# A change to a kernel

A Trainium2 kernel in raw Bass. Each change is traced through the code before it is run; then its result is given, and at the end why.

## The inputs

From the reference program:

~~~python
D_MODEL = 1024
BATCH = 1
SEQ = 512
DEPTH = 2
GRID_W = 64
CTX_LEN = 256
D_MIX = D_MODEL
BRANCH_W = D_MIX // 2
A_HEADS = 8
A_QK = BRANCH_W // (2 * A_HEADS)
A_V = 2 * A_QK
CONV_W = 3
C_HEADS = 8
C_HEAD_DIM = BRANCH_W // C_HEADS
NA_KH = 8
NA_KW = 16
D_GROUPS = 8
D_GROUP_W = BRANCH_W // D_GROUPS
Q_BLOCK = 128
ROPE_BASE = 10000.0
EPS = 1e-6
N_EVEN = (DEPTH + 1) // 2
N_ODD = DEPTH // 2
EVEN_IN = 8 * BRANCH_W
ODD_IN = 6 * BRANCH_W
DEPTH_2 = 1
SSD_HEADS = 8
SSD_HEAD_DIM = 64
SSD_D = SSD_HEADS * SSD_HEAD_DIM
SSD_GROUPS = 2
SSD_STATE = 128
SSD_CONV = 4
SSD_CHUNK = 128
SSD_CONV_DIM = SSD_D + 2 * SSD_GROUPS * SSD_STATE
SSD_COLS = SSD_D + SSD_CONV_DIM + SSD_HEADS
RWKV_HEADS = 8
RWKV_HEAD_DIM = 64
RWKV_D = RWKV_HEADS * RWKV_HEAD_DIM
DECAY_LORA = 64
AAA_LORA = 64
GATE_LORA = 128
RWKV_COLS = 3 * RWKV_D + DECAY_LORA + AAA_LORA + GATE_LORA
RWKV_GN_EPS = 64e-5
D_MIX_2 = SSD_D + RWKV_D
D_IN = SSD_COLS + RWKV_COLS
D_FF = 2816
FFN_CONV = 3
NORM_EPS = 1e-6
def setup_inputs(seed=0):
    out = dict(first_inputs(seed))
    for name, value in second_inputs(seed + 1).items():
        if name != "x":
            out[name + "_2"] = value
    return out
def setup_inputs(seed=0):
    import zlib
    import numpy as np
    out = dict(_drawn_inputs(seed))
    spreads = {}
    factors = {'lam_a': 8.0,
     'rpb_c': 6.343,
     'ssd_conv_b_2': 3.525,
     'ssd_d_2': 3.027,
     'rwkv_w2_2': 8.0,
     'rwkv_a0_2': 4.118,
     'rwkv_k_k_2': 3.667,
     'rwkv_k_a_2': 2.803,
     'rwkv_ln_w_2': 3.634,
     'rwkv_ln_b_2': 8.0,
     'ffn_conv_b_2': 3.793}
    for name, (base, spread) in spreads.items():
        noise = np.random.default_rng([zlib.crc32(name.encode()), seed]).standard_normal(out[name].shape)
        drawn = base * np.exp(spread * noise) if base else spread * noise
        out[name] = __import__('jax').numpy.asarray(drawn.astype(out[name].dtype))
    for name, factor in factors.items():
        out[name] = (out[name] * factor).astype(out[name].dtype)
    return out
~~~

## The kernel

This version passes the check below. Parts that the changes do not touch are left out, as marked.

~~~python
import math
from contextlib import ExitStack
import concourse.bass as bass
import numpy as np
from concourse import mybir
F32 = mybir.dt.float32
F32R = mybir.dt.float32r
ALU = mybir.AluOpType
ACT = mybir.ActivationFunctionType
AX = mybir.AxisListType
P = 128
D = 1024
KD = D // P
S = 512
L = 256
TX = S // P
# ... lines 17 to 20 left out
FT = BW // P
EPS = 1e-6
BANK = 512
# ... lines 24 to 37 left out
RWKV_GN_EPS = 64e-5
# ... lines 39 to 41 left out
    def __init__(self, eng, sem, base=0):
        self.eng, self.sem, self.base, self.n = eng, sem, base, 0
# ... lines 44 to 47 left out
    def link(self, instruction):
        self.inc(instruction)
        self.eng.wait_ge(self.sem, self.base + self.n)
# ... lines 51 to 54 left out
        self.tok = self.at(f"{name}_token_parts", [P, 2, KD, tokens], F32R, self.tok_at)
# ... lines 56 to 58 left out
    def semaphore(self, name):
        handle = self.nc.alloc_semaphore(name)
        self.stage_semaphores.append(handle)
        return handle
# ... lines 63 to 70 left out
def bank(env, b, width=BANK, at=0):
    return env.PS[:, b * BANK + at : b * BANK + at + width]
CW = 256
PASSES = ((0, 0), (0, 1), (1, 0))
class Region:
    def __init__(self, env, prefix, offset):
        self.env, self.prefix, self.offset = env, prefix, offset
# ... lines 78 to 82 left out
    def __init__(self, env, name, source, chunks, parts, ahead=False):
        self.env, self.nc, self.source, self.chunks, self.parts = env, env.nc, source, chunks, parts
        self.hi_done, self.lo_done = env.semaphore(name + "_weights_hi"), env.semaphore(name + "_weights_lo")
# ... lines 86 to 110 left out
    def hi(self, act, i, s, freed=None):
        act.wait_ge(self.env.raw_in[s], self.base[s] + 16 + 16 * i)
        if freed is not None:
            act.wait_ge(*freed)
        self.nc.scalar.copy(self.slot(2 * i + s, s)[:, 0], self.env.raw[s][:]).then_inc(self.hi_done, 1)
    def lo(self, pool, c, s):
        pool.wait_ge(self.hi_done, c + 1)
        parts = self.slot(c, s)
        self.nc.gpsimd.tensor_tensor(parts[:, 1], self.env.raw[s][:], parts[:, 0].bitcast(F32), ALU.subtract).then_inc(
            self.lo_done, 1)
# ... lines 121 to 126 left out
    def transposed(self, s, f, out, tokens, cols=P):
        env = self.env
# ... lines 129 to 137 left out
        env = self.env
        for n, (wp, tp) in enumerate(PASSES):
# ... lines 140 to 148 left out
    wide = [env.at(f"{name}_half{i}", [P, 2, KD, BANK], F32R, offset) for i, offset in enumerate(offsets)]
# ... lines 150 to 155 left out
    done = {unit: n + 1 for n, unit in enumerate(half_tiles)}
    lead_chunks, lead_tokens = lead
    sem = lambda n: env.semaphore(f"{name}_{n}")
    mix_hi, mix_lo, product, squared, based, root_ready, gated, added = (
        sem("mix_hi"), sem("mix_lo"), sem("product"), sem("squared"), sem("based"), sem("root"), sem("gated"), sem("added"))
    resquared, reroot, inverse, scaled, turned, affine_done, hi_done, lo_done, step = (
        sem("resquared"), sem("reroot"), sem("inverse"), sem("scaled"), sem("turned"), sem("affine"), sem("hi_done"), sem("lo_done"),
        sem("step"))
    ss = junk[:, D + 2 * P : D + 2 * P + 4 * tiles].rearrange("p (t x) -> p t x", x=4)
    y, diag = junk[:, 0:D], [junk[:, D + j * P : D + (j + 1) * P] for j in range(2)]
    out = lambda i, h=0, n=2: env.PS[:, (2 * (i % 2) + h) * BANK : (2 * (i % 2) + h + n) * BANK]
    back = lambda i: env.PS[:, (4 + 2 * (i % 2)) * BANK : (6 + 2 * (i % 2)) * BANK].rearrange("p (k t) -> p k t", t=P)
    cols = lambda i: slice(jobs[i][2] * P, (jobs[i][2] + 1) * P)
    part = lambda p, i: env.tok[:, p, :, cols(i)]
# ... lines 170 to 172 left out
        def _(sp):
            for s in range(2):
                sp.wait_ge(ring.lo_done, ring.chunks - 1 + s)
                sp.dma_start(env.raw[s][:], next_ring.source[s]).then_inc(env.raw_in[s], 16)
        @block.gpsimd
        def _(pool):
            for c in range(2, ring.chunks):
                ring.lo(pool, c, c % 2)
            for s in range(2):
                next_ring.lo(pool, s, s)
# ... lines 183 to 187 left out
            def square(i, h):
                if done[i, h] > 1:
                    act.wait_ge(squared, done[i, h] - 1)
                act.wait_ge(product, done[i, h])
                nc.scalar.activation(
                    y[:, h * BANK : (h + 1) * BANK], out(i, h, 1), ACT.Square, scale=D**-0.5, accum_out=ss[:, i, h : h + 1]).then_inc(squared, 1)
            def root(i):
                act.wait_ge(squared, done[i, 1])
                act.wait_ge(based, i + 1)
                nc.scalar.activation(ss[:, i, 1:2], ss[:, i, 1:2], ACT.Sqrt, bias=ss[:, i, 0:1]).then_inc(root_ready, 1)
# ... lines 198 to 207 left out
            def hi(i):
                act.wait_ge(affine_done, i + 1)
                nc.scalar.copy(part(0, i), back(i)).then_inc(hi_done, 1)
# ... lines 211 to 249 left out
            def turn(i):
                x, t = jobs[i][0:2]
                pe.wait_ge(scaled, i + 1)
                if i >= 2:
                    pe.wait_ge(lo_done, i - 1)
                for k in range(KD):
                    m = nc.tensor.matmul(back(i)[:, k, :], x[:, t, k * P : (k + 1) * P], diag[i % 2], start=True, stop=True)
                m.then_inc(turned, 1)
# ... lines 258 to 292 left out
            def invert(i):
                q = ss[:, i, 2:3]
                dve.wait_ge(reroot, i + 1)
                nc.vector.reciprocal(q, q).then_inc(inverse, 1)
            def affine(i):
                gain, shift = jobs[i][4:]
                dve.wait_ge(turned, i + 1)
                m = nc.vector.tensor_tensor(back(i), back(i), wide_column(gain), ALU.mult)
                if shift is not None:
                    st.link(m)
                    m = nc.vector.tensor_tensor(back(i), back(i), wide_column(shift), ALU.add)
                m.then_inc(affine_done, 1)
            def lo(i):
                dve.wait_ge(affine_done, i + 1)
                dve.wait_ge(hi_done, i + 1)
                nc.vector.tensor_tensor(part(1, i), back(i), part(0, i).bitcast(F32), ALU.subtract).then_inc(lo_done, 1)
# ... lines 309 to 342 left out
        rows = mod_row[:, (first + 2 * i) * MW : (first + 2 * i + 2) * MW].rearrange("p (c x) -> p c x", x=MW)
# ... lines 344 to 353 left out
        sem = lambda n: env.semaphore("front_" + n)
        sb = lambda n, shape: ctx.enter_context(nc.sbuf_tensor("front_" + n, shape, F32))
        cond, npre = sb("cond", [P, KD, 32]), sb("npre", [P, 2, KD, 2])
        lam, lam_t, lam_s, ss = sb("lam", [P, 4, A_QK]), sb("lam_t", [P, A_QK]), sb("lam_s", [P, 2]), sb("ss", [P, NT])
# ... lines 358 to 368 left out
        tables_in, swap_ready, rope_done, based, conv_step = sem("tables_in"), sem("swap"), sem("rope_done"), sem("based"), sem("conv_step")
# ... lines 370 to 374 left out
        mod_ready, mod_added, cols_ready, affine = sem("mod_ready"), sem("mod_added"), sem("cols_ready"), sem("affine")
        lam_dot, lam_exp, step = sem("lam_dot"), sem("lam_exp"), sem("step")
        squares, mean_ready, root_ready, scaled, turned, raw_even, raw_odd = (
            sem("squares"), sem("mean"), sem("root"), sem("scaled"), sem("turned"), sem("raw_even"), sem("raw_odd"))
        normed, hi_done, lo_pool, lo_dve = sem("normed"), sem("hi_done"), sem("lo_pool"), sem("lo_dve")
# ... lines 380 to 428 left out
                def lo(j):
                    pool.wait_ge(hi_done, j + 1)
                    pool.wait_ge(normed, j + 1)
                    nc.gpsimd.tensor_tensor(job_part(j, 1), job_norm(j), job_part(j, 0).bitcast(F32), ALU.subtract).then_inc(lo_pool, 1)
# ... lines 433 to 620 left out
                def lo(j):
                    dve.wait_ge(hi_done, j + 1)
                    dve.wait_ge(normed, j + 1)
                    nc.vector.tensor_tensor(job_part(j, 1), job_norm(j), job_part(j, 0).bitcast(F32), ALU.subtract).then_inc(lo_dve, 1)
# ... lines 625 to 692 left out
def load_even_head(eng, head, parts, stack, arrived, which=(0, 1)):
    r = head % (P // A_QK)
    rows = slice(r * A_QK, (r + 1) * A_QK)
    for part in which:
# ... lines 697 to 705 left out
        sem = lambda name: env.semaphore("da_" + name)
        sb = lambda name, shape: ctx.enter_context(nc.sbuf_tensor("da_" + name, shape, F32))
        neg_max, sums, recip, ratio = sb("neg_max", [P, 2]), sb("sums", [P, 2, 2]), sb("recip", [P, 8, 2]), sb("ratio", [P, 1])
# ... lines 709 to 713 left out
        max_ready, exp_done, combined, turned = [sem(f"max{m}") for m in range(2)], [sem(f"exp{m}") for m in range(2)], sem("combined"), sem("turned")
# ... lines 715 to 750 left out
                def turn(u):
                    _, _, _, kts = unit(u)
                    pe.wait_ge(combined, u + 3)
                    pe.wait_ge(turned_out, u + 1)
                    for j in range(len(kts)):
                        r = nc.tensor.transpose(env.PS[:, T0 + j * P : T0 + (j + 1) * P], at[u % 2][:, j * P : (j + 1) * P], env.ident[:])
                    r.then_inc(turned, 1)
# ... lines 758 to 796 left out
                def out(u):
                    hh, qt, _, _ = unit(u)
                    act.wait_ge(pv_ready, u + 3)
                    nc.scalar.activation(
                        O[:, qt, hh * A_V : (hh + 1) * A_V],
                        env.PS[:, O0 + (u % 2) * BANK : O0 + (u % 2) * BANK + A_V],
                        ACT.Copy, scale=recip[:, u % 8, 0:1]).then_inc(o_out, 1)
# ... lines 804 to 830 left out
                def weight(u):
                    dve.wait_ge(dve_step, st.base + st.n)
                    st.inc(nc.vector.scalar_tensor_tensor(
                        ratio[:], recip[:, u % 8, 1:2], env.neg_lam[:], sums[:, u % 2, 0:1], ALU.mult, ALU.mult))
# ... lines 835 to 854 left out
    G = NT * A_HEADS
    with ExitStack() as ctx:
        sem = lambda name: env.semaphore("dp_" + name)
        sb = lambda name, shape: ctx.enter_context(nc.sbuf_tensor("dp_" + name, shape, F32))
        ss = sb("ss", [P, G])
        sq = pT[:, E_K * FT : (E_K + 1) * FT].rearrange("p f t -> p (f t)")
        heads = O[:].rearrange("p t (h d) -> p (t h) d", d=A_V)
        step, mean_ready, root_ready, normed, turned, mixed = (
            sem("step"), sem("mean"), sem("root"), sem("normed"), sem("turned"), sem("mixed"))
        with nc.Block() as block:
            @block.sync
            def _(sp):
                ring.load_rest(sp)
            @block.gpsimd
            def _(pool):
                ring.lo(pool, 0, 0)
                pool.wait_ge(normed, 1)
                ring.lo(pool, 1, 1)
# ... lines 873 to 889 left out
            def _(act):
                for s in range(2):
                    ring.hi(act, 0, s)
                act.wait_ge(mean_ready, 1)
                nc.scalar.activation(ss[:], ss[:], ACT.Sqrt).then_inc(root_ready, 1)
            @block.tensor
            def _(pe):
                pe.wait_ge(normed, 1)
                for f in range(FT):
                    for n, tiles in enumerate((range(TX), range(TX, NT))):
                        for j, t in enumerate(tiles):
                            m = nc.tensor.transpose(bank(env, (2 * f + n) % 8, P, j * P), O[:, t, f * P : (f + 1) * P], env.ident[:])
                        m.then_inc(turned, 1)
# ... lines 903 to 908 left out
        pT, vN = sb(layer, "pT", [P, 5 * FT, ST]), sb(layer, "v", [P, NT, BW])
        flat = pT[:].rearrange("p n t -> p (n t)")
        ring = Ring(env, "even", A["w_in_even"], sum(EVEN_CHUNKS) + 2, env.operands("even", ST), ahead=True)
# ... lines 912 to 927 left out
        mix = [pT[:, g * FT : (g + 1) * FT, :] for g in (E_Q, E_Z)]
        env.ring = Ring(env, "odd", A["w_in_odd"], sum(ODD_CHUNKS) + 4, env.chunk_parts("odd"), ahead=True)
        norm = lambda r: (env.gain[:, 1, :, r], env.shift[:, 1, :, r])
# ... lines 931 to 939 left out
        sem = lambda name: env.semaphore("odd_" + name)
# ... lines 941 to 947 left out
            def _(sp):
                ring.load_rest(sp)
                sp.wait_ge(n_ready, 2 * NT + TX)
                for tensor, source in tables:
                    sp.dma_start(tensor, source).then_inc(tables_in, 16)
                sp.wait_ge(tables_in, 16 * len(tables))
            @block.gpsimd
            def _(pool):
                ring.all_lo(pool, 1)
# ... lines 957 to 1009 left out
    rows = slice(r % 2 * C_HD, (r % 2 + 1) * C_HD)
# ... lines 1011 to 1014 left out
    rows = slice(r % 2 * C_HD, (r % 2 + 1) * C_HD)
# ... lines 1016 to 1022 left out
        sem = lambda name: env.semaphore("ff_" + name)
        token_ready, token_out, feat_ready, mixed, gated, scaled = (
            sem("token"), sem("token_out"), sem("feature"), sem("mixed"), sem("gated"), sem("scaled"))
        hi_done, lo_done = sem("hi_done"), sem("lo_done")
# ... lines 1027 to 1052 left out
            def _(pool):
                for s in range(2):
                    ring.lo(pool, s, s)
# ... lines 1056 to 1087 left out
def stage_neighbourhood(env, pT, kT, vN, parts, stacks, bias, scored, ring):
# ... lines 1089 to 1092 left out
    with ExitStack() as ctx:
        sem = lambda name: env.semaphore("na_" + name)
        sb = lambda name, shape: ctx.enter_context(nc.sbuf_tensor("na_" + name, shape, F32))
# ... lines 1096 to 1098 left out
        top, neg_max, sums, recip = sb("top", [P, 2, 2]), sb("neg_max", [P, 2]), sb("sums", [P, 4, 2]), sb("recip", [P, 16])
        more_bias_in, more_stacked = sem("more_bias_in"), [sem(f"more_stacked{h}") for h in range(2)]
        scores_ready, max_ready, exp_done, turned, turned_out = sem("scores"), sem("max"), sem("exp"), sem("turned"), sem("turned_out")
        pv_ready, o_out, dve_step, inverted, spread = sem("pv"), sem("o_out"), sem("step"), sem("inverted"), sem("spread")
# ... lines 1103 to 1106 left out
        cols = lambda t: slice(t * P, (t + 1) * P)
# ... lines 1108 to 1123 left out
            def _(pool):
                for handle in old:
                    pool.sem_clear(handle)
# ... lines 1127 to 1143 left out
                def turn(u):
                    pe.wait_ge(exp_done, u + 1)
                    if u:
                        pe.wait_ge(turned_out, u)
                    for j in range(NT):
                        r = nc.tensor.transpose(env.PS[:, T0 + j * P : T0 + (j + 1) * P], ex[u % 2][:, cols(j)], env.ident[:])
                    r.then_inc(turned, 1)
# ... lines 1151 to 1221 left out
                def out(n):
                    at = O0 + n % 2 * BANK
                    view = pT[:, O_GN * FT + n // TX, cols(n % TX)]
                    dve.wait_ge(pv_ready, n + 1)
                    dve.wait_ge(spread, n + 1)
                    st.link(nc.vector.tensor_tensor(view, env.PS[:, at + P : at + 2 * P], view, ALU.mult))
                    nc.vector.tensor_tensor(view, env.PS[:, at : at + P], view, ALU.mult).then_inc(o_out, 1)
# ... lines 1229 to 1247 left out
def layer_odd(env):
    nc, A = env.nc, env.A
    with ExitStack() as layer:
        sb = lambda name, shape: layer.enter_context(nc.sbuf_tensor("odd_" + name, shape, F32))
        pT = sb("pT", [P, 3 * FT, S])
# ... lines 1253 to 1283 left out
T_XS, T_B, T_C, T_R, T_K, T_V, T_LO, T_GL = 0, 4, 6, 8, 12, 16, 20, 21
RW_TILES = 14
# ... lines 1286 to 1288 left out
TH = TX * SSD_HEADS
HD = 64
MASKED = 1e30
def stage_second(env, ring, pT, mix, pT_at, rest_at, early, dt_consts, loads):
# ... lines 1293 to 1295 left out
    with ExitStack() as ctx:
        sem = lambda name: env.semaphore("sec_" + name)
        sb = lambda name, shape, dtype=F32: ctx.enter_context(nc.sbuf_tensor("sec_" + name, shape, dtype))
# ... lines 1299 to 1329 left out
        with nc.Block() as block:
# ... lines 1331 to 1424 left out
                def turn(t):
                    pe.wait_ge(normed, t + 1)
                    for f in range(FT):
                        m = nc.tensor.transpose(bank(env, 3, P, f * P), y[:, t % 2, f * P : (f + 1) * P], env.ident[:])
                    m.then_inc(turned, 1)
# ... lines 1430 to 1467 left out
            def _(act):
# ... lines 1469 to 1486 left out
                def norm(t):
# ... lines 1488 to 1490 left out
                    for g in range(2):
                        nc.scalar.activation(
                            junk[:, g * 2 * P : (g + 1) * 2 * P], y[:, t % 2, g * 2 * P : (g + 1) * 2 * P], ACT.Square,
                            accum_out=ss[:, t, g : g + 1]).then_inc(squared, 1)
# ... lines 1495 to 1550 left out
            def _(dve):
                st = Steps(dve, step)
                def convolve(f):
                    dve.wait_ge(based, f + 1)
                    for i in range(3):
                        back = 3 - i
# ... lines 1557 to 1605 left out
                def invert(t):
                    dve.wait_ge(root_ready, t + 1)
                    nc.vector.reciprocal(ss[:, t, :], ss[:, t, :]).then_inc(inverse, 1)
                def mixed(t):
# ... lines 1610 to 1655 left out
CHUNKS = S // RW_CHUNK
G_RB, G_N, G_X, G_AK, G_RK, G_B, G_K, G_A, G_V = range(9)
def head_sums(env, out, src, f):
    nc, C2 = env.nc, env.C2
    for j in range(TX):
        m = nc.tensor.matmul(
            out[32 * j : 32 * (j + 1), :], C2["head"][:, f, :], src[:, j * P : (j + 1) * P], start=f == 0, stop=f == FT - 1)
    return m
def head_spread(env, first_bank, values, f):
    nc, C2 = env.nc, env.C2
    for j in range(TX):
        rows = slice(32 * j, 32 * (j + 1))
        m = nc.tensor.matmul(bank(env, first_bank + j, P, f * P), C2["spread"][rows, f, :], values[rows, :], start=True, stop=True)
    return m
def spread_view(env, first_bank, f):
    banks = env.PS[:, first_bank * BANK : (first_bank + TX) * BANK].rearrange("p (j x) -> p j x", x=BANK)
    return banks[:, :, f * P : (f + 1) * P]
def by_tile(v):
    return v.rearrange("p (j x) -> p j x", x=P)
def stage_rwkv_features(env, pT, W, G, quarter):
    nc, C2 = env.nc, env.C2
    with ExitStack() as ctx:
# ... lines 1678 to 1682 left out
        norm = ctx.enter_context(nc.sbuf_tensor("rwf_norm", [P, P], F32))
# ... lines 1684 to 1686 left out
        u_ready, sig_done, a_done, scaled, g_ready, g_out, sq_done = (
            sem("u"), sem("sig"), sem("a_sig"), sem("scaled"), sem("g"), sem("g_out"), sem("sq"))
        sums_ready, norm_out, inverse_ready, spread_ready, kk_ready = sem("sums"), sem("norm_out"), sem("inverse"), sem("spread"), sem("kk")
        cum_ready, exp_done, step, less_ready = sem("cum"), sem("exp"), sem("step"), sem("less")
        a_ready, b_ready, k_ready, rk_ready, ended = sem("a"), sem("b"), sem("k"), sem("rk"), sem("ended")
        turned, turned_out, bonus_ready = sem("turned"), sem("turned_out"), sem("bonus")
        naturals = [(G_V, v), (G_A, k), (G_B, ended_b), (G_K, ended_k)]
        flat = lambda x: x.rearrange("p f t -> p (f t)")
        chunks = lambda x: x.rearrange("p f (c j) -> p (f c) j", j=RW_CHUNK)
        ends = lambda: W["end"][:].rearrange("p f c -> p (f c)").unsqueeze(2).to_broadcast([P, FT * CHUNKS, RW_CHUNK])
        with nc.Block() as block:
# ... lines 1698 to 1775 left out
            def _(dve):
# ... lines 1777 to 1792 left out
                dve.wait_ge(scaled, FT)
# ... lines 1794 to 1804 left out
                nc.vector.tensor_scalar(chunks(k)[:, :, 0:1], chunks(kkn)[:, :, 0:1], -1.0, None, ALU.mult).then_inc(a_ready, 1)
                dve.wait_ge(step, st.n)
                dve.wait_ge(b_ready, 1)
                nc.vector.tensor_tensor(chunks(ended_b), chunks(bT), ends(), ALU.mult).then_inc(ended, 1)
                nc.vector.tensor_tensor(kT, kT, inv, ALU.mult).then_inc(k_ready, 1)
                dve.wait_ge(k_ready, 1)
                nc.vector.tensor_tensor(chunks(ended_k), chunks(kT), ends(), ALU.mult).then_inc(ended, 1)
# ... lines 1812 to 1814 left out
                dve.wait_ge(turned, TX)
                for f in range(FT):
                    st.inc(nc.vector.tensor_tensor(v[:, f, :], bank(env, f), v[:, f, :], ALU.mult))
# ... lines 1818 to 1824 stand in the diff
        sem = lambda name: env.semaphore("rwc_" + name)
        product, masked = sem("product"), sem("masked")
        first, t1_out, second, x_out, flipped, xt_out, xt_done = ([sem(f"{n}{b}") for b in range(2)] for n in (
            "first", "t1_out", "second", "x_out", "flipped", "xt_out", "xt_done"))
# ... lines 1829 to 1834 stand in the diff
        t1, xt = (lambda b: flat(2 * b)), (lambda b: flat(FT + 2 * b))
        turned = lambda b: xt(b).rearrange("p (a c l) -> p a c l", c=2, l=HD)
        cuts = lambda b: t1(b).rearrange("p (c a l) -> p c a l", c=2, l=HD)
        tiles = lambda v: v.rearrange("p (g l) -> p g l", l=HD)
        pairs = lambda v: v.rearrange("p (a h l) -> p a h l", h=2, l=HD)
        home = lambda n, b: G[:, n, 2 * b : 2 * b + 2, :].rearrange("p t c -> p (t c)")
        eye = lambda n: C2["eye"][:].unsqueeze(1).to_broadcast([P, n, HD])
# ... lines 1842 to 1849 left out
        def done(copy, b, h):
            for c in range(2):
                got = two_banks(4 * b + 2)[half(h)].rearrange("p (a c l) -> p a c l", c=2, l=HD)
                copy(pairs(xt(b))[half(c), :, h, :], got[:, :, c, :]).then_inc(xt_done[b], 1)
        with nc.Block() as block:
            @block.tensor
            def _(pe):
                for p in range(PAIRS):
# ... lines 1858 to 1860 left out
                    for f in (2 * q, 2 * q + 1):
                        out = lambda c, h, at, n: env.PS[half(c), (4 * (p % 2) + 2 * (f % 2) + h) * BANK + at : (4 * (p % 2) + 2 * (f % 2) + h) * BANK + at + n]
                        tok = lambda c: slice(t * P + c * HD, t * P + (c + 1) * HD)
# ... lines 1864 to 1959 left out
                for c in range(1, CHUNKS):
                    tok = slice(c * RW_CHUNK, (c + 1) * RW_CHUNK)
# ... lines 1962 to 1973 left out
                    for f in range(FT):
                        for h in range(2):
                            at = (2 + 2 * (t % 2) + h) * BANK + c % 2 * 256 + f * HD
                            m = nc.tensor.matmul(env.PS[half(h), at : at + HD], state[half(h), f, :], pT[half(h), T_R + f, tok], start=True, stop=True)
# ... lines 1978 to 1980 left out
            def _(pool):
                ends = W["end"][:].rearrange("p f c -> p (f c)").unsqueeze(2).to_broadcast([P, FT * CHUNKS, HD])
                diagonal = pT[:, T_K : T_K + FT, :].rearrange("p f (c l) -> p (f c) l", l=HD)
# ... lines 1984 to 1989 stand in the diff
            def _(act):
                for lv in range(LEVELS - 1):
                    for b in range(2):
                        act.wait_ge(flipped[b], lv + 1)
                        nc.scalar.copy(xt(b), two_banks(4 * b + 2)).then_inc(xt_out[b], 1)
# ... lines 1995 to 1997 left out
                def solved(t):
                    act.wait_ge(w_ready, t + 1)
                    for m in range(2):
                        nc.scalar.copy(w_parts[m][:, t, :].rearrange("p (f h l) -> p f h l", h=2, l=HD), by_pair(0, m)).then_inc(w_out, 1)
                def valued(t):
                    act.wait_ge(n_ready, t + 1)
                    nc.scalar.copy(tokens(0, t), by_chunk(6, 0)).then_inc(n_out, 1)
                    out = y[:, :, t * P : (t + 1) * P].rearrange("p f (c l) -> p f c l", l=HD)
                    nc.scalar.copy(out, by_chunk(6, 1)).then_inc(n_out, 1)
                solved(0)
                for t in range(TX):
                    if t + 1 < TX:
                        solved(t + 1)
# ... lines 2011 to 2018 stand in the diff
                ring.prefetch(sp)
                ring.load_rest(sp)
            @block.vector
            def _(dve):
                for p in range(PAIRS):
                    t, q = p // 2, p % 2
                    dve.wait_ge(product, p + 1)
                    out = G[:, G_RB : G_RK + 1, t, q * 256 : (q + 1) * 256].rearrange("p m (b l) -> p m b l", l=HD)
                    got = env.PS[:, 4 * (p % 2) * BANK : (4 * (p % 2) + 4) * BANK].rearrange("p (b x) -> p b x", x=BANK)[:, :, 0 : 5 * HD]
                    nc.vector.tensor_tensor(
                        out, got.rearrange("p b (m l) -> p m b l", l=HD), C2["masks"][:].unsqueeze(2).to_broadcast([P, 5, 4, HD]), ALU.mult).then_inc(masked, 1)
# ... lines 2030 to 2033 left out
                for lv in range(1, LEVELS):
                    for b in range(2):
                        dve.wait_ge(first[b], lv)
                        nc.vector.tensor_tensor(
                            tiles(t1(b)), tiles(two_banks(4 * b)), C2["level"][:, lv, :].unsqueeze(1).to_broadcast([P, 16, HD]), ALU.mult).then_inc(t1_out[b], 1)
# ... lines 2039 to 2046 left out
                dve.wait_ge(spread, 1)
# ... lines 2048 to 2064 left out
                for c in range(1, CHUNKS):
                    if c < CHUNKS - 1:
                        dve.wait_ge(state_ready, c)
                        for h in range(2):
                            new = pT[half(h), 0:FT, c * HD : (c + 1) * HD]
                            got = env.PS[half(h), h * BANK : h * BANK + 256].rearrange("p (f l) -> p f l", l=HD)
                            nc.vector.tensor_tensor(states[(c + 1) % 2][half(h)], got, new, ALU.add).then_inc(state_out, 1)
# ... lines 2072 to 2129 stand in the diff
def stage_ffn_up(env, ring, down_ring, fT, yb, taps, conv_b):
    nc, A = env.nc, env.A
    with ExitStack() as ctx:
        sem = lambda name: env.semaphore("ffu_" + name)
        ready, based, conv_done, gated, product_done, hi_done, lo_done, step = (
            sem("ready"), sem("based"), sem("conv"), sem("gated"), sem("product"), sem("f_hi"), sem("f_lo"), sem("step"))
# ... lines 2136 to 2138 left out
        with nc.Block() as block:
            @block.sync
            def _(sp):
                ring.load_rest(sp)
                ring.prefetch_next(sp, down_ring)
            @block.gpsimd
            def _(pool):
                ring.all_lo(pool, 1)
                for s in range(2):
                    down_ring.lo(pool, s, s)
            @block.tensor
            def _(pe):
                for s in range(2):
                    pe.wait_ge(ring.lo_done, s + 1)
# ... lines 2153 to 2216 left out
def down_tile(env, ring, fT, c, t, by_half=False):
    order = [(r, n, h) for r in range(2) for n in range(3) for h in range(2)]
    for r, n, h in sorted(order, key=lambda x: x[2]) if by_half else order:
        wp, tp = PASSES[n]
# ... lines 2221 to 2227 left out
def stage_ffn_down(env, ring, fT, gate, Y, store):
    nc, A = env.nc, env.A
    with ExitStack() as ctx:
        sem = lambda name: env.semaphore("ffd_" + name)
        ss = ctx.enter_context(nc.sbuf_tensor("ffd_ss", [P, TX, 2], F32))
        multiplied, half_ready, squared, mean_ready, root_ready, updated, half_updated, step = (
# ... lines 2234 to 2237 left out
        cols = lambda h: slice(h * BANK, (h + 1) * BANK)
        with nc.Block() as block:
# ... lines 2240 to 2249 left out
            def _(pool):
                ring.all_lo(pool, 1)
# ... lines 2252 to 2268 left out
            def _(act):
# ... lines 2270 to 2273 left out
                def root(t):
                    act.wait_ge(mean_ready, t + 1)
                    r = ss[:, t, 1:2] if t == LAST else ss[:, t, 0:1]
                    nc.scalar.activation(r, r, ACT.Sqrt, bias=ss[:, t, 0:1] if t == LAST else 0.0).then_inc(root_ready, 1)
# ... lines 2278 to 2318 left out
def layer_second(env):
    nc, A = env.nc, env.A
    with ExitStack() as block2:
        top = nc.sbuf_base
        with ExitStack() as mixers:
            sb = lambda name, shape: mixers.enter_context(nc.sbuf_tensor("mix_" + name, shape, F32))
            post_mix = sb("post_mix", [P, D])
            mix_at = nc.sbuf_base
            mix = sb("mix", [P, KD, S])
# ... lines 2328 to 2338 left out
            stage_second(env, env.ring, pT, mix, pT_at, mix_at + 4 * FT * S, const(EARLY), const(DT), loads)
            region = Region(env, "rw", env.tok_at)
            G, g = region("chunks", [P, 9, TX, BW]), region("g", [P, FT, S])
            quarter = [w[:].rearrange("p k n -> p (k n)").rearrange("p (f t) -> p f t", t=S) for w in env.raw]
            quarter += [G[:, j].rearrange("p t c -> p (t c)").rearrange("p (f t) -> p f t", t=S) for j in range(2)]
            W = {"g": g, "end": sb("end", [P, FT, CHUNKS])}
            stage_rwkv_features(env, pT, W, G, quarter)
# ... lines 2346 to 2359 stand in the diff
        down_ring = Ring(env, "ffd", down, FF_T // 2, env.chunk_parts("ffd"), ahead=True)
        stage_ffn_up(env, env.ring, down_ring, fT, yb, taps, conv_b)
        stage_ffn_down(env, down_ring, fT, post_ffn[:], yb[:].rearrange("p b h t -> p b (h t)"), env.store)
def build_program(nc, A, out):
# ... lines 2364 to 2366 left out
    with ExitStack() as ctx:
        sb = lambda name, shape: ctx.enter_context(nc.sbuf_tensor(name, shape, F32))
        env.PS = ctx.enter_context(nc.psum_tensor("banks", [P, 8 * BANK], F32))
# ... lines 2370 to 2379 left out
        env.raw_in = [ctx.enter_context(nc.semaphore(f"weight_chunk_in{s}")) for s in range(2)]
        env.raw_count = [0, 0]
        env.even_stacked = [ctx.enter_context(nc.semaphore(f"even_stacked{s}")) for s in range(2)]
        env.bias_in = ctx.enter_context(nc.semaphore("na_bias_in"))
        env.odd_stacked = [ctx.enter_context(nc.semaphore(f"odd_stacked{s}")) for s in range(2)]
# ... lines 2385 to 2402 left out
            def _(sp):
                sp.wait_ge(stored, 16 * (TX + 1))
def chunked(w, width=CW):
    K, N = w.shape
    return np.ascontiguousarray(w.reshape(K // P, P, N // width, width).transpose(2, 1, 0, 3))
# ... lines 2408 to 2421 left out
def dft_constants():
# ... lines 2423 to 2426 left out
    scale = 1.0 / np.sqrt(S * C_HD)
# ... lines 2428 to 2454 left out
def second_arrays(I):
# ... lines 2456 to 2465 left out
    for name, key in (("w0", "rwkv_w0"), ("a0", "rwkv_a0"), ("k_k", "rwkv_k_k"), ("k_a", "rwkv_k_a"), ("ssd_norm", "ssd_norm")):
        a["c2_" + name] = columns(I[key + "_2"][0])
    a["c2_lora"] = np.concatenate([I["rwkv_w2_2"][0], I["rwkv_a2_2"][0]])
    a["c2_g2"] = I["rwkv_g2_2"][0]
    same = np.arange(P)[:, None] // HD == np.arange(P) // HD
    a["c2_r_k"] = np.where(same[:, None], I["rwkv_r_k_2"][0].reshape(FT, P).T[:, :, None], np.float32(0))
# ... lines 2472 to 2478 stand in the diff
    a["ffn_up"] = chunked(up)
    a["ffn_taps"] = I["ffn_conv_w_2"][0].reshape(3, 2, FF_T, P).transpose(3, 1, 2, 0)
    a["ffn_conv_b"] = I["ffn_conv_b_2"][0].reshape(2, FF_T, P).transpose(2, 0, 1)
    a["ffn_down"] = I["ffn_w_down_2"][0].reshape(FF_T // 2, 2, P, D).transpose(0, 2, 1, 3)
    return a
def host_arrays(I):
# ... lines 2485 to 2511 left out
def kernel(**inputs):
# ... lines 2513 to 2517 left out
    A = {k[3:]: nc.dram_tensor(k, v.shape, mybir.dt.from_np(v.dtype), kind="ExternalInput").ap() for k, v in arrays.items()}
# ... lines 2519 to 2522 left out
~~~

## The check

Each version is built for the chip and then run in the instruction-level simulator with its race detector on. The run must end, and the outputs must be finite and agree with the reference within bounds. A version can fail by a data race, a semaphore race, a deadlock, NaN or inf, wrong values, a read of memory that it has not written, or a refusal by the build. The simulator fills memory that was never written with NaN and refuses most reads of bytes that still belong to an earlier tile.

## Change 1, to the kernel above

~~~diff
--- before.py
+++ after.py
@@ -1818,7 +1818,169 @@
 TILES4 = ((0, 0), (0, 1), (1, 0), (1, 1))
 DIAGONAL = ((0, 0), (1, 1), (1, 0), (0, 1))
 half = lambda c: slice(c * HD, (c + 1) * HD)
-def stage_rwkv_core(env, pT, W, G, y, ring):
+LATER_TILES = 2, 3
+def mixed_part(env, p, i):
+    return env.tok[:, p, 0:FT, i * P : (i + 1) * P]
+def mixed_lo(env, mixed, i):
+    hi = mixed_part(env, 0, i).bitcast(F32)
+    return env.nc.gpsimd.tensor_tensor(mixed_part(env, 1, i), mixed[:, :, i * P : (i + 1) * P], hi, ALU.subtract)
+def gained(G):
+    return G[:, G_V]
+def ahead_tile(env, wide, i):
+    for k in range(FT):
+        for n, (wp, tp) in enumerate(PASSES):
+            m = env.nc.tensor.matmul(
+                bank(env, 2 * i + 1), env.tok[:, tp, k, i * P : (i + 1) * P], wide[0][:, wp, k, :], start=k == 0 and n == 0, stop=False)
+    return m
+def stage_out_rest(env, x, gate, gain, mix, ring, wide, next_ring, junk):
+    nc = env.nc
+    sem = lambda n: env.semaphore(f"out2_{n}")
+    mix_hi, mix_lo, product, squared, based, root_ready, gated, added = (
+        sem("mix_hi"), sem("mix_lo"), sem("product"), sem("squared"), sem("based"), sem("root"), sem("gated"), sem("added"))
+    resquared, reroot, inverse, scaled, turned, affine_done, hi_done, lo_done, step = (
+        sem("resquared"), sem("reroot"), sem("inverse"), sem("scaled"), sem("turned"), sem("affine"), sem("hi_done"), sem("lo_done"),
+        sem("step"))
+    ss = junk[:, D + 2 * P : D + 2 * P + 4 * TX].rearrange("p (t x) -> p t x", x=4)
+    y, diag = junk[:, 0:D], [junk[:, D + j * P : D + (j + 1) * P] for j in range(2)]
+    out = lambda i: env.PS[:, 2 * i * BANK : (2 * i + 2) * BANK]
+    back = lambda i: out(i).rearrange("p (k t) -> p k t", t=P)
+    cols = lambda i: slice(i * P, (i + 1) * P)
+    part = lambda p, i: env.tok[:, p, :, cols(i)]
+    wide_gain = gain.unsqueeze(2).to_broadcast([P, KD, P])
+    done = lambda i, h: (0 if h else TX) + i + 1
+    with nc.Block() as block:
+        @block.sync
+        def _(sp):
+            for s in range(2):
+                sp.wait_ge(ring.lo_done, ring.chunks - 1 + s)
+                sp.dma_start(env.raw[s][:], next_ring.source[s]).then_inc(env.raw_in[s], 16)
+        @block.gpsimd
+        def _(pool):
+            pool.wait_ge(mix_lo, TX)
+            for c in range(2, ring.chunks):
+                ring.lo(pool, c, c % 2)
+            for s in range(2):
+                next_ring.lo(pool, s, s)
+        @block.scalar
+        def _(act):
+            def square(i, h):
+                n = done(i, h)
+                if n > 1:
+                    act.wait_ge(squared, n - 1)
+                act.wait_ge(product, n)
+                nc.scalar.activation(
+                    y[:, h * BANK : (h + 1) * BANK], bank(env, 2 * i + h), ACT.Square, scale=D**-0.5, accum_out=ss[:, i, h : h + 1]).then_inc(squared, 1)
+            def root(i):
+                act.wait_ge(squared, done(i, 0))
+                act.wait_ge(based, i + 1)
+                nc.scalar.activation(ss[:, i, 1:2], ss[:, i, 1:2], ACT.Sqrt, bias=ss[:, i, 0:1]).then_inc(root_ready, 1)
+            def norm(i):
+                act.wait_ge(added, i + 1)
+                nc.scalar.activation(y, x[:, i, :], ACT.Square, scale=D**-0.5, accum_out=ss[:, i, 2:3]).then_inc(resquared, 1)
+                act.wait_ge(resquared, i + 1)
+                nc.scalar.activation(ss[:, i, 2:3], ss[:, i, 2:3], ACT.Sqrt, bias=env.eps[:]).then_inc(reroot, 1)
+                act.wait_ge(inverse, i + 1)
+                if i >= 2:
+                    act.wait_ge(turned, i - 1)
+                nc.scalar.activation(diag[i % 2], env.ident[:], ACT.Copy, scale=ss[:, i, 2:3]).then_inc(scaled, 1)
+            def hi(i):
+                act.wait_ge(affine_done, i + 1)
+                nc.scalar.copy(part(0, i), back(i)).then_inc(hi_done, 1)
+            for i in range(TX):
+                nc.scalar.copy(env.tok[:, 0, FT:KD, cols(i)], mix[:, :, cols(i)]).then_inc(mix_hi, 1)
+            for i in range(TX):
+                square(i, 1)
+            for s in range(2):
+                next_ring.hi(act, 0, s, (product, TX))
+            for i in range(TX):
+                square(i, 0)
+                root(i)
+                if 2 <= i:
+                    hi(i - 2)
+                norm(i)
+            for i in (TX - 2, TX - 1):
+                hi(i)
+        @block.tensor
+        def _(pe):
+            def turn(i):
+                pe.wait_ge(scaled, i + 1)
+                for k in range(KD):
+                    m = nc.tensor.matmul(back(i)[:, k, :], x[:, i, k * P : (k + 1) * P], diag[i % 2], start=True, stop=True)
+                m.then_inc(turned, 1)
+            for i in range(TX):
+                pe.wait_ge(mix_lo, i + 1)
+                for k in range(FT, KD):
+                    for n, (wp, tp) in enumerate(PASSES):
+                        m = nc.tensor.matmul(
+                            bank(env, 2 * i + 1), env.tok[:, tp, k, cols(i)], wide[0][:, wp, k, :], start=False, stop=k == KD - 1 and n == 2)
+                m.then_inc(product, 1)
+            pe.wait_ge(ring.lo_done, ring.chunks)
+            for i in range(TX):
+                for k in range(KD):
+                    if i >= 2 and k == 2:
+                        turn(i - 2)
+                    for n, (wp, tp) in enumerate(PASSES):
+                        m = nc.tensor.matmul(
+                            bank(env, 2 * i), env.tok[:, tp, k, cols(i)], wide[1][:, wp, k, :], start=k == 0 and n == 0, stop=k == KD - 1 and n == 2)
+                m.then_inc(product, 1)
+            for n in range(4):
+                c, f = n // 2, n % 2
+                if f == 0:
+                    pe.wait_ge(next_ring.lo_done, c + 1)
+                    pe.wait_ge(lo_done, 2)
+                for k in range(KD):
+                    if (n, k) == (0, FT):
+                        turn(TX - 2)
+                    if (n, k) == (2, 2):
+                        turn(TX - 1)
+                    for i, (wp, tp) in enumerate(PASSES):
+                        nc.tensor.matmul(
+                            bank(env, n, LEAD), next_ring.parts[c][:, wp, k, f * P : (f + 1) * P], env.tok[:, tp, k, 0:LEAD],
+                            start=k == 0 and i == 0, stop=k == KD - 1 and i == 2)
+        @block.vector
+        def _(dve):
+            st = Steps(dve, step)
+            def residual(i):
+                r = ss[:, i, 1:2]
+                dve.wait_ge(squared, done(i, 0))
+                nc.vector.tensor_scalar(ss[:, i, 0:1], ss[:, i, 0:1], EPS, None, ALU.add).then_inc(based, 1)
+                dve.wait_ge(root_ready, i + 1)
+                st.link(nc.vector.reciprocal(r, r))
+                nc.vector.scalar_tensor_tensor(out(i), out(i), r, gate, ALU.mult, ALU.mult).then_inc(gated, 1)
+                dve.wait_ge(gated, i + 1)
+                nc.vector.tensor_tensor(x[:, i, :], out(i), x[:, i, :], ALU.add).then_inc(added, 1)
+            def invert(i):
+                q = ss[:, i, 2:3]
+                dve.wait_ge(reroot, i + 1)
+                nc.vector.reciprocal(q, q).then_inc(inverse, 1)
+            def affine(i):
+                dve.wait_ge(turned, i + 1)
+                nc.vector.tensor_tensor(back(i), back(i), wide_gain, ALU.mult).then_inc(affine_done, 1)
+            def lo(i):
+                dve.wait_ge(affine_done, i + 1)
+                dve.wait_ge(hi_done, i + 1)
+                nc.vector.tensor_tensor(part(1, i), back(i), part(0, i).bitcast(F32), ALU.subtract).then_inc(lo_done, 1)
+            for i in range(TX):
+                dve.wait_ge(mix_hi, i + 1)
+                hi = env.tok[:, 0, FT:KD, cols(i)].bitcast(F32)
+                nc.vector.tensor_tensor(env.tok[:, 1, FT:KD, cols(i)], mix[:, :, cols(i)], hi, ALU.subtract).then_inc(mix_lo, 1)
+            residual(0)
+            invert(0)
+            residual(1)
+            invert(1)
+            affine(0)
+            lo(0)
+            residual(2)
+            affine(1)
+            lo(1)
+            invert(2)
+            residual(3)
+            affine(2)
+            lo(2)
+            invert(3)
+            affine(3)
+            lo(3)
+def stage_rwkv_core(env, pT, W, G, mixed, y, ring):
     nc, C2 = env.nc, env.C2
     PAIRS = 2 * TX
     with ExitStack() as ctx:
@@ -1829,6 +1991,7 @@
         w_ready, w_out, qm_ready, qm_out, z_ready, z_out, n_ready, n_out = (
             sem("w"), sem("w_out"), sem("qm"), sem("qm_out"), sem("z"), sem("z_out"), sem("n"), sem("n_out"))
         spread, state_ready, state_out, y_ready, y_out = sem("diag"), sem("state"), sem("state_out"), sem("y"), sem("y_out")
+        mixed_hi = sem("mixed_hi")
         col = lambda h: slice(h * HD, (h + 1) * HD)
         flat = lambda s: pT[:, s : s + 2, :].rearrange("p n t -> p (n t)")
         raw = [w[:].rearrange("p k n -> p (k n)") for w in env.raw]
@@ -1984,6 +2147,9 @@
                 pool.wait_ge(product, PAIRS)
                 pool.wait_ge(x_out[1], 1)
                 nc.gpsimd.tensor_tensor(diagonal, eye(FT * CHUNKS), ends, ALU.mult).then_inc(spread, 1)
+                for i in LATER_TILES:
+                    pool.wait_ge(mixed_hi, i - LATER_TILES[0] + 1)
+                    mixed_lo(env, mixed, i)
                 for s in range(2):
                     ring.lo(pool, s, s)
             @block.scalar
@@ -2011,8 +2177,17 @@
                     if t:
                         valued(t - 1)
                 valued(TX - 1)
+                for i in LATER_TILES:
+                    nc.scalar.copy(mixed_part(env, 0, i), mixed[:, :, i * P : (i + 1) * P]).then_inc(mixed_hi, 1)
                 for s in range(2):
                     ring.hi(act, 0, s)
+                for i in range(LATER_TILES[0]):
+                    nc.scalar.copy(mixed_part(env, 0, i), mixed[:, :, i * P : (i + 1) * P])
+                for f in range(FT):
+                    nc.scalar.activation(gained(G)[:, f, :], W["g"][:, f, :], ACT.Copy, scale=C2["ln_w"][:, f : f + 1])
+                for f in range(FT):
+                    v = pT[:, T_V + f, :]
+                    nc.scalar.activation(v, v, ACT.Identity, bias=C2["ln_b"][:, f : f + 1])
             @block.sync
             def _(sp):
                 sp.wait_ge(z_ready, TX)
@@ -2072,58 +2247,80 @@
                     if c % 2 == 0:
                         output(c // 2 - 1)
                 output(TX - 1)
-def stage_rwkv_post(env, pT, W, G, y, ring):
+def stage_rwkv_post(env, pT, W, G, y, mixed, ring, wide):
     nc, C2 = env.nc, env.C2
     old = env.retired(ring)
     with ExitStack() as ctx:
         sem = lambda name: env.semaphore("rwp_" + name)
-        var = ctx.enter_context(nc.sbuf_tensor("rwp_var", [P, P], F32))
-        mean_ready, centred, squared, sums_ready, var_ready, root_ready, inverse_ready, spread_ready, normed, shifted = (
-            sem("mean"), sem("centred"), sem("squared"), sem("sums"), sem("var"), sem("root"), sem("inverse"), sem("spread"), sem("normed"), sem("shifted"))
-        sq = G[:, G_RB]
+        var, warm = (ctx.enter_context(nc.sbuf_tensor("rwp_" + n, [P, w], F32)) for n, w in (("var", P), ("warm", 1)))
+        mean_ready, centred, squared, sums_ready, var_ready, root_ready, inverse_ready, spread_ready, normed, weighted = (
+            sem("mean"), sem("centred"), sem("squared"), sem("sums"), sem("var"), sem("root"), sem("inverse"), sem("spread"), sem("normed"), sem("weighted"))
+        shifted, mixed_done = sem("shifted"), sem("mixed_done")
+        sq = G[:, G_N]
         with nc.Block() as block:
             @block.tensor
             def _(pe):
                 for f in range(FT):
-                    nc.tensor.matmul(bank(env, f), C2["mean"][:], y[:, f, :], start=True, stop=True).then_inc(mean_ready, 1)
-                pe.wait_ge(centred, 1)
+                    nc.tensor.matmul(bank(env, 2 * f), C2["mean"][:], y[:, f, :], start=True, stop=True).then_inc(mean_ready, 1)
                 for f in range(FT):
                     pe.wait_ge(squared, f + 1)
-                    m = head_sums(env, bank(env, 4, P), sq[:, f, :], f)
+                    m = head_sums(env, bank(env, 0, P), sq[:, f, :], f)
                 m.then_inc(sums_ready, 1)
+                ahead_tile(env, wide, LATER_TILES[0])
                 pe.wait_ge(inverse_ready, 1)
                 for f in range(FT):
-                    head_spread(env, 4, var, f).then_inc(spread_ready, 1)
+                    for j in range(TX):
+                        rows = slice(32 * j, 32 * (j + 1))
+                        m = nc.tensor.matmul(bank(env, 2 * j, P, f * P), C2["spread"][rows, f, :], var[rows, :], start=True, stop=True)
+                m.then_inc(spread_ready, 1)
+                for i in LATER_TILES[1:]:
+                    ahead_tile(env, wide, i)
+                for i in range(LATER_TILES[0]):
+                    pe.wait_ge(mixed_done, i + 1)
+                    ahead_tile(env, wide, i)
             @block.vector
             def _(dve):
                 for f in range(FT):
                     dve.wait_ge(mean_ready, f + 1)
-                    nc.vector.tensor_tensor(y[:, f, :], y[:, f, :], bank(env, f), ALU.subtract).then_inc(centred, 1)
+                    nc.vector.tensor_tensor(y[:, f, :], y[:, f, :], bank(env, 2 * f), ALU.subtract).then_inc(centred, 1)
+                    v = pT[:, T_V + f, :]
+                    nc.vector.tensor_tensor(v, v, W["g"][:, f, :], ALU.mult).then_inc(shifted, 1)
+                def weight(f):
+                    dve.wait_ge(centred, f + 1)
+                    dve.wait_ge(squared, f + 1)
+                    nc.vector.tensor_tensor(y[:, f, :], y[:, f, :], gained(G)[:, f, :], ALU.mult).then_inc(weighted, 1)
+                weight(0)
+                weight(1)
                 dve.wait_ge(sums_ready, 1)
-                nc.vector.tensor_scalar(var[:], bank(env, 4, P), 1.0 / HD, RWKV_GN_EPS, ALU.mult, ALU.add).then_inc(var_ready, 1)
+                nc.vector.tensor_scalar(var[:], bank(env, 0, P), 1.0 / HD, RWKV_GN_EPS, ALU.mult, ALU.add).then_inc(var_ready, 1)
+                weight(2)
                 dve.wait_ge(root_ready, 1)
                 nc.vector.reciprocal(var[:], var[:]).then_inc(inverse_ready, 1)
-                dve.wait_ge(centred, FT)
-                dve.wait_ge(spread_ready, FT)
+                weight(3)
+                dve.wait_ge(spread_ready, 1)
                 for f in range(FT):
-                    nc.vector.scalar_tensor_tensor(
-                        by_tile(y[:, f, :]), by_tile(y[:, f, :]), C2["ln_w"][:, f : f + 1], spread_view(env, 4, f), ALU.mult, ALU.mult).then_inc(normed, 1)
+                    dve.wait_ge(weighted, f + 1)
+                    for j in range(TX):
+                        tile = y[:, f, j * P : (j + 1) * P]
+                        nc.vector.tensor_tensor(tile, tile, bank(env, 2 * j, P, f * P), ALU.mult).then_inc(normed, 1)
+                dve.wait_ge(shifted, FT)
                 for f in range(FT):
-                    dve.wait_ge(normed, f + 1)
-                    nc.vector.scalar_tensor_tensor(
-                        y[:, f, :], y[:, f, :], C2["ln_b"][:, f : f + 1], pT[:, T_V + f, :], ALU.add, ALU.add).then_inc(shifted, 1)
-                for f in range(FT):
-                    dve.wait_ge(shifted, f + 1)
-                    nc.vector.tensor_tensor(y[:, f, :], y[:, f, :], W["g"][:, f, :], ALU.mult)
+                    dve.wait_ge(normed, TX * (f + 1))
+                    nc.vector.tensor_tensor(y[:, f, :], y[:, f, :], pT[:, T_V + f, :], ALU.add)
             @block.scalar
             def _(act):
+                nc.scalar.activation(warm[:], env.eps[:], ACT.Sqrt)
                 for f in range(FT):
                     act.wait_ge(centred, f + 1)
                     nc.scalar.activation(sq[:, f, :], y[:, f, :], ACT.Square).then_inc(squared, 1)
                 act.wait_ge(var_ready, 1)
                 nc.scalar.activation(var[:], var[:], ACT.Sqrt).then_inc(root_ready, 1)
+                for s in range(2):
+                    ring.hi(act, 1, s)
             @block.gpsimd
             def _(pool):
+                for i in range(LATER_TILES[0]):
+                    mixed_lo(env, mixed, i).then_inc(mixed_done, 1)
                 for handle in old:
                     pool.sem_clear(handle)
     env.release(old)
@@ -2346,14 +2543,12 @@
             y = mix[:, FT:KD, :]
             wide, chunks = weight_halves(env, "out2", (env.tok_at + 8 * KD * S, pT_at))
             ring = Ring(env, "out2", A["w_out_2"], D // CW, chunks, ahead=True)
-            stage_rwkv_core(env, pT, W, G, y, ring)
-            stage_rwkv_post(env, pT, W, G, y, ring)
             env.operands("ffn", S)
+            stage_rwkv_core(env, pT, W, G, mix[:, 0:FT, :], y, ring)
+            stage_rwkv_post(env, pT, W, G, y, mix[:, 0:FT, :], ring, wide)
             junk = pT[:, 16:20, :].rearrange("p f t -> p (f t)")
             env.ring = Ring(env, "ffu", A["ffn_up"], FF_T, env.chunk_parts("ffu"), ahead=True)
-            stage_out(
-                env, "out2", [(env.X, TX, 0, post_mix[:], env.pre_ffn[:], None)], [mix[:, 0:FT, :], mix[:, FT:KD, :]],
-                ring, wide, env.ring, (2, LEAD), 2 * TX - 2, junk)
+            stage_out_rest(env, env.X, post_mix[:], env.pre_ffn[:], y, ring, wide, env.ring, junk)
         fT = env.at("ffn_f_parts", [P, 2, FF_T, S], F32R, top)
         yb = env.at("ffn_conv", [P, 2, 2, S], F32, env.tok_at + 8 * KD * S)
         down = A["ffn_down"].rearrange("c p r n -> c p (r n)").rearrange("c p (k n) -> c p k n", n=CW)
@@ -2472,7 +2667,7 @@
     a["c2_dt_bias"], a["c2_a_log"] = np.tile(I["ssd_dt_bias_2"][0], TX), np.tile(I["ssd_a_log_2"][0], TX)
     a["c2_ssd_d"] = np.repeat(I["ssd_d_2"][0], HD)
     a["c2_ln_w"], a["c2_ln_b"] = columns(I["rwkv_ln_w_2"][0]), columns(I["rwkv_ln_b_2"][0])
-    a["w_out_2"] = chunked(I["w_out_2"][0])
+    a["w_out_2"] = chunked(I["w_out_2"][0])[[2, 3, 0, 1]]
     a["pre_mix"], a["pre_ffn"] = columns(I["pre_mix_norm_2"][0]), columns(I["pre_ffn_norm_2"][0])
     a["post_mix"], a["post_ffn"] = I["post_mix_norm_2"][0], I["post_ffn_norm_2"][0]
     up = I["ffn_w_up_2"][0].reshape(D, 2, FF_T, P).transpose(0, 2, 1, 3).reshape(D, 2 * D_FF)
~~~

### Trace

1. The hunks, in order.
 - New `mixed_part`, `mixed_lo`, `gained`, `ahead_tile` address `env.tok`, `G_V`, and banks `2 * i + 1`.
 - New `stage_out_rest` replaces `stage_out`: 17 semaphores `out2_*`, scratch in `junk`, all eight banks.
 - Core: takes `mixed`, adds `mixed_hi`. Pool adds two `mixed_lo`. ACT adds copies, `gained` and the `ln_b` add.
 - Post: banks move to `2 * f`, `sq` to `G_N`; adds `warm`, `weighted`, `mixed_done`, `ahead_tile`, `ring.hi(act, 1, s)`.
 - Layer: `env.operands("ffn", S)` moves before the core.
 - Host: `w_out_2` chunks are reordered `[[2, 3, 0, 1]]`.

2. Overlap of `env.tok` and `G`. Both start at `env.tok_at`. A `G` slab is 4·512 floats, 8 KiB. `env.tok` is [P, 2, 8, 512]: part 0 with k 0..3 is slab 0 (`G_RB`), k 4..7 slab 1 (`G_N`); part 1 is slabs 2 (`G_X`) and 3. `wide[0]` at `env.tok_at + 8 * KD * S` (32 KiB) covers slabs 4..7, and `G_V` is slab 8, so `gained` lies outside both. `sq` in `G_N` misses the k 0..3 halves that `mixed_part` fills.

3. Do the core's new writes destroy slabs still being read? The ACT copies stand after `valued(TX - 1)`, which waits `n_ready` 4. Most PE readers of `G_RB`, `G_X` and `G_V` are left out. The printed tail reads `state` and `pT[..., T_R + f, tok]`, not `G`. Nothing printed conflicts.

4. Pool in the core waits `mixed_hi` 1 and 2 for tiles 2 and 3. ACT raises it in that order, before `ring.hi(act, 0, s)`, so `ring.lo` on Pool can still proceed. The operands are all in SBUF.

5. Post, PSUM. Mean matmuls go to banks 0, 2, 4, 6. `head_sums` overwrites bank 0 after `squared` 1; ACT squares only after `centred` 1, which is DVE's read of bank 0. The removed `pe.wait_ge(centred, 1)` is thus covered. Spread matmuls wait `inverse_ready`, whose chain holds `sums_ready`, `squared` 4 and `centred` 4, so the mean banks are free. Row tile j has its own bank `2 * j`, as the Trainium skill asks of row tiles. `ahead_tile` uses odd banks 5, 7, 1, 3.

6. Post, arithmetic. Core gives `gained` = g·ln_w and v + ln_b; post forms (v + ln_b)·g and y·gained·rstd, then the sum. That equals the removed (norm·ln_w + ln_b + v)·g. `weight(f)` waits `squared` f+1, so ACT has read `y` first. `normed` reaches 4(f+1) per f, matching `TX * (f + 1)`.

7. Weight order. Source chunks 2, 3 now come first, so `wide[0]` holds columns 512..1023. `ahead_tile` writes bank 2i+1, the second half of `out(i)`; `wide[1]` feeds bank 2i. The numbers agree. `ring.hi(act, 1, s)` writes chunks 2 and 3 into `wide[1]`, the first 32 KiB of `pT`, slots 0..15; post uses only `T_V` = 16..19.

8. `stage_out_rest`, first part. ACT raises `mix_hi` to 4, DVE `mix_lo` to 4, PE continues banks 1, 3, 5, 7 with `start=False` and raises `product` to 4. `square(i, 1)` uses done = 1..4. Pool runs `ring.lo` for c = 2, 3 after `mix_lo` 4, with `ring.hi_done` 4 from post. `ring.lo_done` reaches 4, SP loads the next chunks, ACT's `next_ring.hi` waits `product` 4. This part ends.

9. Second part, i = 0 and 1. PE raises `product` to 5 and 6. ACT runs `square(0, 0)` (`squared` 5) and `root(0)`, which waits `based` 1 from DVE `residual(0)`. Then `norm(0)` waits `added` 1 and `inverse` 1, which `residual(0)` and `invert(0)` give. `scaled` is 1. Trip i = 1 is alike: `based` 2, `added` 2, `inverse` 2, `scaled` 2. No `hi` is called, since `if 2 <= i:` is false.

10. PE tile 2 at k = 2 calls `turn(0)`, which waits `scaled` 1 and is met; `turned` becomes 1. Banks 0 and 1 were last read by the add that raised `added`, ahead of `scaled`. `product` then reaches 7.

11. DVE after `invert(1)`: the order printed is `affine(0)`, `lo(0)`, `residual(2)`. `affine(0)` waits `turned` 1, runs, `affine_done` = 1. `lo(0)` runs `dve.wait_ge(hi_done, i + 1)`, needing the stage's own `hi_done` at 1.

12. Who raises that `hi_done`? Only ACT's `hi(i)`: `nc.scalar.copy(part(0, i), back(i)).then_inc(hi_done, 1)`. The increments inside `Ring` go to `self.hi_done`, another semaphore. The first call is `hi(i - 2)` with i = 2.

13. ACT at i = 2: `square(2, 0)` waits `squared` 6 and `product` 7 and runs, giving `squared` 7. Next, before `hi(0)`, comes `root(2)`: `act.wait_ge(squared, done(i, 0))` is met at 7, then `act.wait_ge(based, i + 1)` needs `based` 3.

14. Who raises `based` to 3? Only `residual`, one increment each: `.then_inc(based, 1)`. The third is `residual(2)`, which follows `lo(0)` on DVE. So ACT waits in `root(2)` for `residual(2)`; DVE waits in `lo(0)` for `hi(0)`; and `hi(0)` is behind `root(2)` on ACT.

15. Could another engine break the ring? PE goes on through tile 3 with `turn(1)` on `scaled` 2, then stops at `pe.wait_ge(lo_done, 2)`. It touches neither `based` nor `hi_done`. Pool and SP touch neither. The wait sits in the engine's own stream ahead of the activation, so ACT cannot pass it. The stall does not depend on timing.

16. Weighing. Core and post show no printed fault; a race over left-out readers of `G` is only possible. The cycle of steps 11 to 14 is certain on every schedule: ACT at `based` ≥ 3 with `based` = 2, DVE at `hi_done` ≥ 1 with `hi_done` = 0. The forecast is that the version will stop in `stage_out_rest` and fail as a deadlock.

Verdict before the run: it deadlocks (chance of passing: 3 in 100).

### Result

The version deadlocked.

~~~text
DeadlockException: Deadlock detected!
simulate(): machine quiescent with 51 timeline(s) still parked — deadlock:
  core 0 I-13634: parked on SemWait { wait: SyncWait { sync_type: semaphore, id: 217, ant_name: Some("out2_based"), wait_mode: sem_ge_imm, wait_value: Some(3), wait_reg: None }, receive_overhead_ns: 8 }
  core 0 I-13834: parked on SemWait { wait: SyncWait { sync_type: semaphore, id: 228, ant_name: Some("out2_lo_done"), wait_mode: sem_ge_imm, wait_value: Some(2), wait_reg: None }, receive_overhead_ns: 29 }
[cut]
~~~

## Trying a fix

Steps 11 to 14 found it: `out2_based` at 3 is ACT's `root(2)`; `out2_lo_done` at 2 is PE, blocked downstream. The same slip recurs: `lo(1)` precedes `invert(2)` and `residual(3)`, `lo(2)` precedes `invert(3)`. DVE must follow ACT's order: `residual(i)`, `lo(i - 2)`, `invert(i)`.

~~~diff
--- before.py
+++ after.py
@@ -1970,13 +1970,13 @@
             invert(1)
             affine(0)
+            residual(2)
             lo(0)
-            residual(2)
+            invert(2)
             affine(1)
+            residual(3)
             lo(1)
-            invert(2)
-            residual(3)
+            invert(3)
             affine(2)
             lo(2)
-            invert(3)
             affine(3)
             lo(3)
~~~

`residual(2)` frees `root(2)`, so `hi(0)` frees `lo(0)`, and `invert(2)` lets `norm(2)` finish; tile 3 repeats this. `lo_done` 2 then frees PE for `turn(2)` and `turn(3)`. Counts and waits stay the same, and the moved calls touch different tiles, banks and columns of `ss`. A race or wrong value hidden behind the stop, likely in left-out readers of `G` or in the lead matmuls, remains the main risk. Chance of passing: 85 in 100.

The patched version passed the check.

The run confirms the new order in the simulator; the patched version was not run on a chip. The patch cures the fault: each wait and count remains. On DVE, `lo(0)` now follows `residual(2)`, `affine(1)` and `lo(1)` follow `invert(2)`, `lo(1)` also follows `residual(3)`, and `affine(2)` and `lo(2)` follow `invert(3)`. "DVE must follow ACT's order" is too strong: the `hi` calls in ACT's loop are another place to mend. The later inversions that the try names were never run apart.

## Why change 1 failed

Each queue issues in order, so a wait can never be met when its producer stands behind a wait that needs, directly or through other queues, an instruction behind the first wait. This must hold of no trip. The rule comes from the code's waits. Before the change `stage_out` did this work; its order is left out, and that version passed.

The Trainium skill's page "Debugging Trainium Hangs" lists unsatisfiable semaphore waits as a cause of hangs, so a chip would hang too (not run).

The trace in hindsight. The forecast was right. Steps 11 to 14 decided it, and they hold: `lo(0)` before `residual(2)` on DVE, `root(2)` before `hi(0)` on ACT. Recounted, `based` is 2, `hi_done` 0, `squared` 7, and `product` reaches 8 after tile 3. Step 15's stop of PE at `lo_done` 2 appears in the message. The printed part of the message does not show DVE's wait for `hi_done`; that wait follows from the printed code.

The trace stopped at the first cycle. Those behind it were not traced: `norm(2)` needs `invert(2)`, and `root(3)` needs `residual(3)`, both behind `lo(1)`; `norm(3)` needs `invert(3)`, behind `lo(2)`. Step 16 left open "a race over left-out readers of `G`"; the patched version keeps those core and post lines, so the checker found none there. Steps 3 and 16 rested on left-out lines for these readers.

To carry over. When a change sets or alters the order of work on engines that wait on each other, walk their queues in issue order. For each wait, check that its producer is not behind a wait that needs, directly or through other queues, an instruction behind the first wait. Continue past the first cycle to the last trip.
